# A change to a kernel

A Trainium2 kernel in Tile. Each change is traced through the code before it is run; then its result is given, and at the end why.

## The inputs

From the reference program:

~~~python
D_MODEL = 1024
BATCH = 1
SEQ = 1024
DEPTH = 2
CTX_LEN = 256
GRID_W = 64
NORM_EPS = 1e-6
D_MIX = D_MODEL
RG_WIDTH = D_MIX // 4
SSD_WIDTH = D_MIX // 4
DA_WIDTH = D_MIX - RG_WIDTH - SSD_WIDTH
RG_HEADS = 4
RG_BLOCK = RG_WIDTH // RG_HEADS
RG_CONV = 4
RG_C = 8.0
SSD_HEADDIM = 64
SSD_HEADS = SSD_WIDTH // SSD_HEADDIM
SSD_GROUPS = 2
SSD_STATE = 64
SSD_CONV = 4
SSD_CHUNK = 128
SSD_XBC = SSD_WIDTH + 2 * SSD_GROUPS * SSD_STATE
DA_HEADS = 4
DA_HEAD_DIM = DA_WIDTH // (2 * DA_HEADS)
DA_V_DIM = 2 * DA_HEAD_DIM
ROPE_BASE = 10000.0
Q_BLOCK = 128
D_FF = ((8 * D_MODEL + 3 * 256 - 1) // (3 * 256)) * 256
IN_SIZES = (RG_WIDTH, RG_WIDTH, SSD_WIDTH, SSD_XBC, 2 * SSD_HEADS, DA_WIDTH, DA_WIDTH, DA_HEADS * DA_V_DIM)
D_IN = sum(IN_SIZES)
IN_OFFSETS = tuple(int(v) for v in np.cumsum(IN_SIZES)[:-1])
kernel_name = "hybrid_rglru_ssd_diffattn_dit_block"
F32 = jnp.float32
~~~

The reference program's inputs, by name, type and shape:

~~~text
x: float32 [1, 1024, 1024]
c: float32 [1, 1024]
ctx: float32 [1, 256, 1024]
c_ctx: float32 [1024]
w_mod: float32 [2, 1024, 6144]
b_mod: float32 [2, 6144]
norm1_g: float32 [2, 1024]
w_in: float32 [2, 1024, 2824]
rg_conv_w: float32 [2, 4, 256]
rg_conv_b: float32 [2, 256]
rg_w_a: float32 [2, 2, 4, 64, 64]
rg_b_a: float32 [2, 2, 256]
rg_w_x: float32 [2, 2, 4, 64, 64]
rg_b_x: float32 [2, 2, 256]
rg_lambda: float32 [2, 2, 256]
ssd_conv_w: float32 [2, 4, 512]
ssd_conv_b: float32 [2, 512]
ssd_dt_bias: float32 [2, 2, 4]
ssd_a_log: float32 [2, 2, 4]
ssd_d: float32 [2, 4]
ssd_norm_g: float32 [2, 256]
da_lambda: float32 [2, 4, 64]
da_subln_g: float32 [2, 128]
w_out: float32 [2, 1024, 1024]
norm2_g: float32 [2, 1024]
w_gate: float32 [2, 1024, 2816]
w_up: float32 [2, 1024, 2816]
w_down: float32 [2, 2816, 1024]
final_norm_g: float32 [1024]
~~~

## The kernel

This version passes the check below. Parts that the changes do not touch are left out, as marked.

~~~python
import math
from contextlib import ExitStack
import concourse.bass as bass
import concourse.tile as tile
from concourse import mybir
from concourse._compat import with_exitstack
F32 = mybir.dt.float32
F32R = mybir.dt.float32r
AF = mybir.ActivationFunctionType
ALU = mybir.AluOpType
AX = mybir.AxisListType
P = 128
DM = 1024
KD = 8
NCX = 256
NLAT = 1024
T = NCX + NLAT
DEPTH = 2
DFF = 2816
# ... lines 20 to 25 stand in the diff
GAP = 3
LAT0 = NCX + GAP
PADW = NCX + GAP + NLAT + GAP
CVW = NCX + GAP + NLAT
SEGS = ((0, 0, 256), (256, LAT0, 512), (768, LAT0 + 512, 512))
R_BMOD, R_N1, R_N2, R_RCW, R_RCB, R_RBA, R_RBX, R_RLAM = 0, 48, 56, 64, 72, 74, 78, 82
R_SCW, R_SCB, R_SNG, R_SUB, NROW = 86, 102, 106, 108, 109
@with_exitstack
def kernel_body(ctx: ExitStack, tc: tile.TileContext, I, out, dbg=None):
    nc = tc.nc
    sy = nc.sync
# ... lines 37 to 40 left out
    const = ctx.enter_context(tc.tile_pool(name="const", bufs=1))
    wp = ctx.enter_context(tc.tile_pool(name="wp", bufs=1))
    tmp = ctx.enter_context(tc.tile_pool(name="tmp", bufs=6))
    uid = [0]
# ... lines 45 to 52 stand in the diff
        PS[0] = open_pool("ps", n, bass.MemoryType.PSUM)
    def close_banks():
        PS[0].release()
    def bank(shape):
        return PS[0].tile(shape, F32, tag="b", name=nm("b"))
    def t2k(shape, dt=F32):
        return tmp.tile(shape, dt, tag="t", name=nm("t"))
# ... lines 60 to 67 left out
    def split(hi, lo, src, lo_eng=None):
        act.copy(hi, src)
        (lo_eng or dve).tensor_tensor(lo, src, hi.bitcast(F32), ALU.subtract)
    def weave(dep, fill):
        need = 0
        for more in dep:
            need += more
            while need > 0:
                got = next(fill, None)
                if got is None:
                    break
                need -= got
    def run(gen):
        for _ in gen:
            pass
# ... lines 83 to 88 stand in the diff
            self.i = self.nd = self.ns = 0
        def add(self, parts, shape, eng=None, scale=None):
            self.specs.append((parts, shape, eng, scale))
        def dma(self):
            while self.nd < len(self.specs) and self.nd < self.ns + RAWB:
                parts, shape = self.specs[self.nd][:2]
                t = wp.tile(shape, F32, tag="raw", name=nm("wr"), bufs=RAWB)
                for dst, src in parts:
                    sy.dma_start(t if dst is None else t[dst], src)
                self.raw[self.nd] = t
                self.nd += 1
        def prepare(self, upto):
            while self.ns < min(upto, len(self.specs)):
                self.dma()
                _, shape, eng, scale = self.specs[self.ns]
                t = self.raw.pop(self.ns)
                hi = wp.tile(shape, F32R, tag="hi", name=nm("wh"), bufs=SPLB)
                lo = wp.tile(shape, F32R, tag="lo", name=nm("wl"), bufs=SPLB)
# ... lines 107 to 114 left out
        def get(self):
            self.prepare(self.i + 1)
            self.i += 1
            return self.out.pop(self.i - 1)
        def ahead(self, n=1):
            self.prepare(self.i + n)
    W = Weights()
    def cols(w, c0, n=P):
        return w[:, c0:c0 + n].rearrange("(k p) f -> p k f", p=P)
# ... lines 124 to 159 stand in the diff
    dve.memset(oh[:, 0, 0:64], 1.0)
# ... lines 161 to 215 stand in the diff
        act.activation(e, e, AF.Exp, scale=-1.0)
        dve.tensor_scalar(s, e, 2.0, None, ALU.add)
        dve.reciprocal(s, s)
        dve.tensor_tensor(s, s, e, ALU.mult)
        dve.tensor_tensor(s2, s, s, ALU.mult)
        dve.tensor_scalar(q, s2, 1.0 / 17, None, ALU.mult)
        for i in (15, 13, 11, 9, 7, 5, 3):
            dve.scalar_tensor_tensor(q, q, 1.0 / i, s2, ALU.add, ALU.mult)
# ... lines 224 to 248 stand in the diff
    cx = t2k([P, 16])
    dve.tensor_copy(cx, cps)
    cth = t2k([P, 16])
    act.activation(cth, cx, AF.Tanh, scale=0.5)
    dve.scalar_tensor_tensor(cth, cth, 1.0, cx, ALU.add, ALU.mult)
# ... lines 254 to 277 stand in the diff
        if k == 0:
            ADA[0] = PS[0].tile([P, 256], F32, tag="ada", name=nm("ada"), bufs=1)
        ps = ADA[0]
        for j in range(4):
            pe.matmul(ps[32 * j:32 * j + 32, :], cst[:, k, :], raw[:, j, :],
                      start=(k == 0), stop=(k == KD - 1), tile_position=(0, 32 * j))
# ... lines 284 to 302 left out
    def dram(shape, name):
        return tc.dram_tile(shape, F32, name=nm(name))
    def norm_add(acc, h, b, d):
        s0, n = BLK[b]
        if d == 0:
            act.activation(acc, h[:, d, s0:s0 + n], AF.Square)
        else:
# ... lines 310 to 339 stand in the diff
        return norm(h, b, lambda d: A1[l][:, v, d:d + 1], lambda d: sect(l, 0, b, d), x, acc, pl)
    def norm2(l, h, b, x, acc=None):
        v = 1 if b == "c" else 0
        return norm(h, b, lambda d: A2[l][:, v, d:d + 1], lambda d: sect(l, 3, b, d), x, acc)
    def new_x(xp, b):
        n = BLK[b][1]
        return (xp.tile([P, KD, n], F32R, tag="xh" + b, name=nm("xh")),
                xp.tile([P, KD, n], F32R, tag="xl" + b, name=nm("xl")))
    def proj(w, X, b):
        n = BLK[b][1]
        ps = bank([P, n])
# ... lines 351 to 354 left out
    def ptime(b):
        return BLK[b][1] * 24 * 0.417e-3
    def unit(X, blks, evac, done=None, ada=0):
# ... lines 358 to 366 left out
        act.activation(t, ps, AF.Tanh, scale=0.5)
        dve.scalar_tensor_tensor(dst, t, 1.0, ps, ALU.add, ALU.mult)
    for l in range(DEPTH):
        last = l == DEPTH - 1
# ... lines 371 to 386 left out
        for hd in range(4):
            wcol(w_in, C_K + hd * P, dve)
            wcol(w_in, C_Q + hd * P, None, 0.125)
        for b in ("ab" if last else "cab"):
            for d in range(KD):
                wcol(I["w_out"][l], d * P)
        for fp in range(NF // 2):
            for fi in range(2):
                wcol(I["w_gate"][l], (2 * fp + fi) * P)
                wcol(I["w_up"][l], (2 * fp + fi) * P)
# ... lines 397 to 422 stand in the diff
        half = par[l]["half"]
        ca = par[l]["ca"]
        ob = "ab" if last else "cab"
        mixD = [dram([P, T], "mix") for _ in range(8)]
        qD = [dram([P, T], "q") for _ in range(4)]
        kD = [dram([P, T], "k") for _ in range(4)]
# ... lines 429 to 438 stand in the diff
        for n_, s_ in (("raw", [P, 10, 8]), ("dt", [P, 10, 8]), ("a", [P, 10, 8]), ("ah", [P, 10, 8]), ("al", [P, 10, 8]),
# ... lines 440 to 448 stand in the diff
            pool.memset(pad[:, 2 + NCX:2 + NCX + GAP], 0.0)
            pool.memset(pad[:, PADW - 1:PADW], 0.0)
            def evac(b, ps):
                s0, n = BLK[b]
                o = 2 + (s0 if b == "c" else s0 + GAP)
# ... lines 454 to 461 left out
        RGS = {}
        def rgx_unit(ch):
            return conv_unit(lambda j: R_RCW + 2 * j + ch, R_RCB + ch, pt, lambda cv: RGS.__setitem__(("x", ch), cv), "xc")
        def rgg_unit(ch):
            G = rgt("G")
            RGS["g", ch] = G
            def evac(b, ps):
                s0, n = BLK[b]
                o = s0 if b == "c" else s0 + GAP
                act.activation(G[:, o:o + n], ps, AF.Gelu_apprx_tanh)
            return unit(X, ob, evac)
# ... lines 473 to 480 left out
        def z_unit(c2):
            def evac(b, ps):
                s0, n = BLK[b]
                zt = t2k([P, n])
                silu2(zt, ps)
                sy.dma_start(zD[:, c2, s0:s0 + n], zt)
            return unit(X, ob, evac)
        def rglru(ch):
            xc = RGS["x", ch]
            G = RGS["g", ch]
# ... lines 491 to 497 stand in the diff
                    bd[d, wi] = t
            H = []
            yield 4
            for d in range(2):
                R, IX, A, Q = rgt("R"), rgt("I"), rgt("A"), rgt("Q")
# ... lines 503 to 509 left out
                cc = 2 * d + ch
# ... lines 511 to 535 left out
        def v_half(hv):
            w4 = [W.get(), W.get()]
            n = 256 if hv else 264
            for j in range(10):
                b = "c" if j < 2 else ("a" if j < 6 else "b")
                o = j * P - BLK[b][0]
                ps = bank([P, n])
# ... lines 543 to 550 stand in the diff
                    dve.tensor_copy(dtp["raw"][:, j, :], ps[:, 256:264])
                else:
# ... lines 553 to 560 stand in the diff
        weave(rglru(0), f1 := lazy(*[(lambda c=c: xbc_unit(c)) for c in (2, 3, 0, 1)]))
# ... lines 562 to 568 stand in the diff
            def st(shape, tag, bufs=1, dt=F32, p=sp):
                return p.tile(shape, dt, tag=tag, name=nm(tag), bufs=bufs)
            dve.tensor_tensor(dtraw, dtraw, bc8[l][:, 0:1, :].to_broadcast([P, 10, 8]), ALU.add)
            softplus(dtv.rearrange("p j c -> p (j c)"), dtraw.rearrange("p j c -> p (j c)"), [P, 80])
            dve.tensor_tensor(adt, dtv, bc8[l][:, 1:2, :].to_broadcast([P, 10, 8]), ALU.mult)
            act.copy(adhr, adt)
            act.copy(adh, adhr.bitcast(F32))
# ... lines 576 to 589 stand in the diff
            pool.memset(Hent[64:128, 1, :], 0.0)
            XIN, XT, BWS, OTH = {}, {}, {}, {}
            def load_x(j):
                XIN[j] = st([P, 4, P], "xin", 4)
                sy.dma_start(XIN[j], xbcD[:, :, j * P:(j + 1) * P])
# ... lines 595 to 741 left out
        def qk_unit(hd, isq):
            dst = (qD if isq else kD)[hd]
            def evac(b, ps):
                s0, n = BLK[b]
                y = t2k([P, n])
                if b == "c":
                    act.copy(y, ps)
                else:
                    o = s0 - NCX
                    rt = t2k([P, n])
                    dve.stream_shuffle(rt, ps, [i ^ 16 for i in range(32)])
                    dve.tensor_tensor(y, ps, cosT[:, o:o + n], ALU.mult)
                    pool.tensor_tensor(rt, rt, sinT[:, o:o + n], ALU.mult)
# ... lines 755 to 761 stand in the diff
        sy.dma_start(cosT, I["k_rope"][:, 0, :])
# ... lines 763 to 806 stand in the diff
            return NCX if qb == 0 else T
# ... lines 808 to 847 stand in the diff
            if part == 0:
                HD["o", hd, qb] = bank([P, 256])
            op = HD["o", hd, qb]
# ... lines 851 to 906 stand in the diff
            s0, n = BLK[b]
            sy.dma_start(h[:, :, s0:s0 + n], hD[:, :, s0:s0 + n])
            mx = new_x(xp, b)
            for k in range(KD):
                mr = t2k([P, n])
# ... lines 912 to 914 left out
        def outproj(b, mx):
            s0, n = BLK[b]
            ACC[b] = None
            acc = None
# ... lines 919 to 929 stand in the diff
            mx = load_mix(b)
            g = outproj(b, mx)
            if pend is not None:
                next(g)
                weave(pend, g)
            run(g)
# ... lines 936 to 941 stand in the diff
                s0, n = BLK[b]
                g = proj(wg, X2, b)
                u = proj(wu, X2, b)
# ... lines 945 to 952 stand in the diff
                    adaln_step(96)
                yield 2 * ptime(b)
        def down(b, wd, acc=False):
# ... lines 956 to 972 stand in the diff
                g = gate_up(fi, ob)
                if pend is not None:
                    early = [next(g) for _ in range(len(ob) - 1)] if False else None
                    weave(pend, g_lim(g, len(ob) - 1))
                    pend = None
# ... lines 978 to 982 left out
            elif not last:
                X = {}
                for b in ob:
# ... lines 986 to 988 left out
                    run(g)
                    X[b] = new_x(xp, b)
                    if b == "c":
                        preload(LN_EXP)
                    pend = norm1(1, h, b, X[b], ACC[b])
# ... lines 994 to 999 stand in the diff
    gr = wp.tile([P, DM], F32, tag="raw", name=nm("gr"), bufs=RAWB)
    sy.dma_start(gr, I["final_norm_g"].partition_broadcast(P))
    for j in range(2, 10):
        ps2 = []
        ss = t2k([P, 4])
# ... lines 1005 to 1014 left out
        o = wp.tile([P, DM], F32, tag="hi" if j % 2 else "lo", name=nm("fo"), bufs=SPLB)
        for q in range(2):
            dve.scalar_tensor_tensor(o[:, 512 * q:512 * q + 512], ps2[q].rearrange("p a b -> p (a b)"), ss[:, 3:4],
                                     gr[:, 512 * q:512 * q + 512], ALU.mult, ALU.mult)
        sy.dma_start(out[0, (j - 2) * P:(j - 1) * P, :], o)
# ... lines 1020 to 1028 stand in the diff
def _shape_constants():
    import numpy as np
    f = np.float32
# ... lines 1032 to 1034 left out
    half = 32
# ... lines 1036 to 1043 left out
    rope = np.stack([np.concatenate([cos, cos]), np.concatenate([sin, sin])], axis=1)
# ... lines 1045 to 1063 left out
~~~

## The check

Each version is built for the chip and then run in the instruction-level simulator with its race detector on. The run must end, and the outputs must be finite and agree with the reference within bounds. A version can fail by a data race, a semaphore race, a deadlock, NaN or inf, wrong values, a read of memory that it has not written, or a refusal by the build. The simulator fills memory that was never written with NaN and refuses most reads of bytes that still belong to an earlier tile. Tile gives a tile its slot at its first write; tiles of one tag take their slots in the order in which the code first writes them, while other ready work may be reordered; a deadlock over slots is found when the kernel is built.

## Change 1, to the kernel above

~~~diff
--- before.py
+++ after.py
@@ -20,6 +20,7 @@
 NF = DFF // P
 EPS = 1e-6
 RAWB, SPLB, ADAB = 2, 3, 2
+TAILQ = 2
 BLK = {"c": (0, 256), "a": (256, 512), "b": (768, 512)}
 C_RGX, C_RGG, C_Z, C_XBC, C_DT, C_Q, C_K, C_V = 0, 256, 512, 768, 1280, 1288, 1800, 2312
 LN_EXP = "natural_log_exp_and_others"
@@ -45,8 +46,10 @@
     def nm(s):
         uid[0] += 1
         return f"{s}{uid[0]}"
-    def open_pool(name, bufs=1, space=None):
+    def open_pool(name, bufs=1, space=None, side=None):
         kw = {} if space is None else {"space": space}
+        if side is not None:
+            kw["side"] = side
         return tc.alloc_tile_pool(name=nm(name), bufs=bufs, reuse_waits="tile", **kw)
     PS = [None]
     def open_banks(n):
@@ -83,6 +86,15 @@
     def chain(*gens):
         for g in gens:
             yield from g
+    def alternate(*gens):
+        gens = list(gens)
+        while gens:
+            for g in list(gens):
+                got = next(g, None)
+                if got is None:
+                    gens.remove(g)
+                else:
+                    yield got
     class Weights:
         def __init__(self):
             self.specs, self.raw, self.out = [], {}, {}
@@ -124,36 +136,37 @@
     def preload(name):
         return tc.keep_in_program_order(act.preload_act_table_set(name))
     open_banks(7)
-    xp = open_pool("x")
-    hf = open_pool("hf")
+    hf = open_pool("hf", side="right")
     h = hf.tile([P, KD, T], F32, name=nm("h"))
+    st0 = open_pool("st0", side="right")
+    stx = open_pool("stx")
     XT0 = {}
     def load_in(i):
         src = I["ctx"][0, i * P:(i + 1) * P, :] if i < 2 else I["x"][0, (i - 2) * P:(i - 1) * P, :]
-        XT0[i] = wp.tile([P, DM], F32, tag=("hi", "lo")[i % 2], name=nm("xt"), bufs=SPLB)
+        XT0[i] = stx.tile([P, DM], F32, name=nm("xt"))
         sy.dma_start(XT0[i], src)
     def tr_in(i):
-        if i + 6 < 10:
-            load_in(i + 6)
         for q in range(2):
             ps = bank([P, 4, P])
             for j in range(4):
                 pe.transpose(ps[:, j, :], XT0[i][:, (4 * q + j) * P:(4 * q + j + 1) * P], ident)
             (dve.tensor_copy if q else act.copy)(h[:, 4 * q:4 * q + 4, i * P:(i + 1) * P], ps)
-    for i in range(4):
-        load_in(i)
+    load_in(0)
+    load_in(1)
     cr = const.tile([16, P], F32, name="cr")
+    ident = const.tile([P, P], F32, name="ident")
     act.dma_start(cr[0:8, :], I["c"].rearrange("o (k p) -> (o k) p", p=P))
     act.dma_start(cr[8:16, :], I["c_ctx"].rearrange("(k p) -> k p", p=P))
-    cm = const.tile([P, 4, P], F32, name="cm")
-    ident = const.tile([P, P], F32, name="ident")
     act.dma_start(ident, I["k_ident"])
-    act.dma_start(cm, I["k_masks"])
-    M_LE, M_GE, M_GT, M_LT = (cm[:, i, :] for i in range(4))
+    cm = const.tile([P, 2, P], F32, name="cm")
+    cm2 = t2k([P, 2, P])
+    act.dma_start(cm, I["k_masks"][:, 0:2, :])
+    act.dma_start(cm2, I["k_masks"][:, 2:4, :])
+    M_LE, M_GE = cm[:, 0, :], cm[:, 1, :]
     gtr = const.tile([P, P], F32R, name="gtr")
     ltr = const.tile([P, P], F32R, name="ltr")
     ohr = const.tile([P, 2, P], F32R, name="ohr")
-    oh = const.tile([P, 2, P], F32, name="oh")
+    oh = t2k([P, 2, P])
     ones = const.tile([P, P], F32, name="ones")
     epsc = const.tile([P, 1], F32, name="epsc")
     dve.memset(oh, 0.0)
@@ -161,55 +174,9 @@
     dve.memset(oh[:, 1, 64:128], 1.0)
     dve.memset(ones, 1.0)
     dve.memset(epsc, EPS)
-    act.copy(gtr, M_GT)
-    act.copy(ltr, M_LT)
+    act.copy(gtr, cm2[:, 0, :])
+    act.copy(ltr, cm2[:, 1, :])
     act.copy(ohr, oh)
-    prmT, bc8, dsk, nlam = [], [], [], []
-    for l in range(DEPTH):
-        pr = t2k([NROW, P])
-        def rows(r0, src):
-            n = src.shape[0]
-            act.dma_start(pr[r0:r0 + n, :], src)
-        rows(R_BMOD, I["b_mod"][l].rearrange("(r p) -> r p", p=P))
-        rows(R_N1, I["norm1_g"][l].rearrange("(r p) -> r p", p=P))
-        rows(R_N2, I["norm2_g"][l].rearrange("(r p) -> r p", p=P))
-        rows(R_RCW, I["rg_conv_w"][l].rearrange("j (r p) -> (j r) p", p=P))
-        rows(R_RCB, I["rg_conv_b"][l].rearrange("(r p) -> r p", p=P))
-        rows(R_RBA, I["rg_b_a"][l].rearrange("j (r p) -> (j r) p", p=P))
-        rows(R_RBX, I["rg_b_x"][l].rearrange("j (r p) -> (j r) p", p=P))
-        rows(R_RLAM, I["rg_lambda"][l].rearrange("j (r p) -> (j r) p", p=P))
-        rows(R_SCW, I["ssd_conv_w"][l].rearrange("j (r p) -> (j r) p", p=P))
-        rows(R_SCB, I["ssd_conv_b"][l].rearrange("(r p) -> r p", p=P))
-        rows(R_SNG, I["ssd_norm_g"][l].rearrange("(r p) -> r p", p=P))
-        rows(R_SUB, I["da_subln_g"][l].rearrange("(r p) -> r p", p=P))
-        ps = bank([P, P])
-        pe.transpose(ps[:, 0:NROW], pr, ident[0:NROW, 0:NROW])
-        t = const.tile([P, NROW], F32, name=nm("prm"))
-        dve.tensor_copy(t, ps[:, 0:NROW])
-        prmT.append(t)
-        b8 = const.tile([P, 2, 8], F32, name=nm("b8"))
-        act.dma_start(b8[:, 0, :], I["ssd_dt_bias"][l].rearrange("a h -> (a h)").partition_broadcast(P))
-        act.dma_start(b8[:, 1, :], I["ssd_a_log"][l].rearrange("a h -> (a h)").partition_broadcast(P))
-        act.activation(b8[:, 1, :], b8[:, 1, :], AF.Exp)
-        dve.tensor_scalar(b8[:, 1, :], b8[:, 1, :], -1.0, None, ALU.mult)
-        bc8.append(b8)
-        dk = const.tile([P, 2], F32, name=nm("dk"))
-        dsrc = I["ssd_d"][l].rearrange("(g h) -> h g", h=2)
-        for hh in range(2):
-            act.dma_start(dk[64 * hh:64 * hh + 64, :], dsrc[hh].partition_broadcast(64))
-        dsk.append(dk)
-        lam_init = 0.8 - 0.6 * math.exp(-0.3 * l)
-        lv = t2k([P, 4, 64])
-        act.dma_start(lv, I["da_lambda"][l].rearrange("a d -> (a d)").partition_broadcast(P).rearrange("p (a d) -> p a d", a=4))
-        lw = const.tile([P, 4], F32, name=nm("lw"))
-        pr2 = t2k([P, 2, 64])
-        dve.tensor_tensor(pr2[:, 0, :], lv[:, 0, :], lv[:, 1, :], ALU.mult)
-        dve.tensor_tensor(pr2[:, 1, :], lv[:, 2, :], lv[:, 3, :], ALU.mult)
-        dve.tensor_reduce(lw[:, 0:2], pr2, AX.X, ALU.add)
-        act.activation(lw[:, 0:2], lw[:, 0:2], AF.Exp)
-        dve.tensor_tensor(lw[:, 2:3], lw[:, 1:2], lw[:, 0:1], ALU.subtract)
-        dve.tensor_scalar(lw[:, 3:4], lw[:, 2:3], -lam_init, None, ALU.add)
-        nlam.append(lw[:, 3:4])
     def softplus(dst, x, shape):
         e, s, s2, q = (t2k(shape) for _ in range(4))
         dve.scalar_tensor_tensor(e, x, -1.0, x, ALU.mult, ALU.max)
@@ -224,25 +191,6 @@
         dve.scalar_tensor_tensor(q, q, 1.0, s, ALU.add, ALU.mult)
         dve.tensor_scalar(q, q, 2.0, None, ALU.mult)
         dve.scalar_tensor_tensor(dst, x, 0.0, q, ALU.max, ALU.add)
-    par = []
-    for l in range(DEPTH):
-        t = prmT[l]
-        d = {}
-        half = const.tile([P, NROW], F32, name=nm("hf"))
-        dve.tensor_scalar(half, t, 0.5, None, ALU.mult)
-        d["half"] = half
-        ca = const.tile([P, 2, 4], F32, name=nm("ca"))
-        nl = t2k([P, 4])
-        dve.tensor_scalar(nl, t[:, R_RLAM:R_RLAM + 4], -1.0, None, ALU.mult)
-        softplus(ca[:, 0, :], nl, [P, 4])
-        dve.tensor_scalar(ca[:, 1, :], ca[:, 0, :], 4.0, None, ALU.mult)
-        dve.tensor_scalar(ca[:, 0, :], ca[:, 0, :], -4.0, None, ALU.mult)
-        d["ca"] = ca
-        lam_init = 0.8 - 0.6 * math.exp(-0.3 * l)
-        gs = const.tile([P, 1], F32, name=nm("gs"))
-        dve.tensor_scalar(gs, t[:, R_SUB:R_SUB + 1], 1.0 - lam_init, None, ALU.mult)
-        d["gs"] = gs
-        par.append(d)
     cst = const.tile([P, KD, 32], F32, name="cst")
     cps = bank([P, 16])
     pe.transpose(cps, cr, ident[0:16, 0:16])
@@ -254,24 +202,25 @@
     dve.memset(cst, 0.0)
     for v in range(2):
         dve.tensor_scalar(cst[:, :, v:v + 1].rearrange("p k o -> p (k o)"), cth[:, 8 * v:8 * v + 8], 0.5, None, ALU.mult)
+    prmT, bc8, dsk, nlam = [], [], [], []
     modT = [const.tile([P, 2, 48], F32, name=nm("mod")) for _ in range(DEPTH)]
     A1 = [const.tile([P, 2, 8], F32, name=nm("A1")) for _ in range(DEPTH)]
     A2 = [const.tile([P, 2, 8], F32, name=nm("A2")) for _ in range(DEPTH)]
     ADA = {"dma": 0, "i": 0}
     ADA_STEPS = [(l, g, half, k) for l in range(DEPTH) for g in range(3) for half in range(2) for k in range(KD)]
-    def adaln_dma(upto):
+    def adaln_dma(upto, pl=None):
         while ADA["dma"] < min(upto, len(ADA_STEPS)):
             l, g, half, k = ADA_STEPS[ADA["dma"]]
-            t = wp.tile([P, 4, 256], F32, tag="ada", name=nm("aw"), bufs=ADAB)
+            t = (pl or wp).tile([P, 4, 256], F32, tag="ada", name=nm("aw"), bufs=12 if pl else ADAB)
             src = I["w_mod"][l][k * P:(k + 1) * P, 2048 * g:2048 * (g + 1)].rearrange("p (j n) -> p j n", j=4)
             sy.dma_start(t, src[:, :, 256 * half:256 * half + 256])
             ADA["w", ADA["dma"]] = t
             ADA["dma"] += 1
-    def adaln_step(upto):
+    def adaln_step(upto, pl=None):
         i = ADA["i"]
         if i >= upto:
             return
-        adaln_dma(i + ADAB)
+        adaln_dma(min(i + 12, 16) if pl else i + ADAB, pl)
         ADA["i"] += 1
         l, g, half, k = ADA_STEPS[i]
         raw = ADA.pop(("w", i))
@@ -310,30 +259,37 @@
             sq = t2k([P, n])
             act.activation(sq, h[:, d, s0:s0 + n], AF.Square)
             dve.tensor_tensor(acc, acc, sq, ALU.add)
-    def new_acc(b, pl=None):
-        tag = "nacc" if pl is None else "nacc" + b
-        return (pl or tmp).tile([P, BLK[b][1]], F32, tag=tag, name=nm("nacc"), bufs=1)
+    def new_acc(b):
+        return tmp.tile([P, BLK[b][1]], F32, tag="nacc", name=nm("nacc"), bufs=1)
     def norm(h, b, A, Sh, x, acc=None, pl=None):
         s0, n = BLK[b]
-        if acc is None:
-            acc = new_acc(b, pl)
-            for d in range(KD):
-                norm_add(acc, h, b, d)
-        yield 2.5
         ps = bank([P, n])
-        pe.matmul(ps, ones, acc, start=True, stop=True)
         if pl is None:
+            pe.matmul(ps, ones, acc, start=True, stop=True)
             rstd = tmp.tile([P, n], F32, tag="nrs", name=nm("nrs"), bufs=1)
         else:
-            rstd = acc
+            for d in range(KD):
+                sq = t2k([P, n])
+                act.activation(sq, h[:, d, s0:s0 + n], AF.Square)
+                pe.matmul(ps, ones, sq, start=(d == 0), stop=(d == KD - 1))
+            rstd = pl.tile([P, n], F32, name=nm("nrs")) if b == "b" else tmp.tile([P, n], F32, tag={"c": "nacc", "a": "nrs"}[b], name=nm("nrs"), bufs=1)
+            yield 0
         act.activation(rstd, ps, AF.Ln, scale=1.0 / DM, bias=epsc)
         act.activation(rstd, rstd, AF.Exp, scale=-0.5)
         yield 0
+        if callable(x):
+            x = x()
         for d in range(KD):
             t = t2k([P, n])
-            (dve if d % 3 == 1 else pool).tensor_tensor(t, h[:, d, s0:s0 + n], rstd, ALU.mult)
-            dve.tensor_scalar(t, t, A(d), Sh(d), ALU.mult, ALU.add)
-            split(x[0][:, d, :], x[1][:, d, :], t)
+            if d % 2:
+                dve.scalar_tensor_tensor(t, h[:, d, s0:s0 + n], A(d), rstd, ALU.mult, ALU.mult)
+                act.activation(x[0][:, d, :], t, AF.Identity, bias=Sh(d))
+                dve.scalar_tensor_tensor(x[1][:, d, :], t, Sh(d), x[0][:, d, :].bitcast(F32), ALU.add, ALU.subtract)
+            else:
+                pool.tensor_tensor(t, h[:, d, s0:s0 + n], rstd, ALU.mult)
+                act.activation(x[0][:, d, :], t, AF.Identity, scale=A(d), bias=Sh(d))
+                act.activation(t, t, AF.Identity, scale=A(d), bias=Sh(d))
+                dve.tensor_tensor(x[1][:, d, :], t, x[0][:, d, :].bitcast(F32), ALU.subtract)
             yield 1.2
     def norm1(l, h, b, x, acc=None, pl=None):
         v = 1 if b == "c" else 0
@@ -397,26 +353,107 @@
             for fi in range(2):
                 f = 2 * fp + fi
                 W.add([(None, I["w_down"][l][f * P:(f + 1) * P, :])], [P, DM])
-    for i in (4, 5):
+    hD = dram([P, KD, T], "hD")
+    prm_rows = [stx.tile([NROW, P], F32, name=nm("pr")) for _ in range(DEPTH)]
+    rows = ((R_BMOD, "b_mod", "(r p) -> r p"), (R_N1, "norm1_g", "(r p) -> r p"), (R_N2, "norm2_g", "(r p) -> r p"),
+            (R_RCW, "rg_conv_w", "j (r p) -> (j r) p"), (R_RCB, "rg_conv_b", "(r p) -> r p"),
+            (R_RBA, "rg_b_a", "j (r p) -> (j r) p"), (R_RBX, "rg_b_x", "j (r p) -> (j r) p"),
+            (R_RLAM, "rg_lambda", "j (r p) -> (j r) p"), (R_SCW, "ssd_conv_w", "j (r p) -> (j r) p"),
+            (R_SCB, "ssd_conv_b", "(r p) -> r p"), (R_SNG, "ssd_norm_g", "(r p) -> r p"), (R_SUB, "da_subln_g", "(r p) -> r p"))
+    small = [(l, *r) for l in range(DEPTH) for r in rows]
+    def load_row(n):
+        for _ in range(n):
+            if small:
+                l, r0, name, how = small.pop(0)
+                src = I[name][l].rearrange(how, p=P)
+                sy.dma_start(prm_rows[l][r0:r0 + src.shape[0], :], src)
+    for i in range(4):
+        adaln_dma(i + 1, stx)
+    for i in range(2, 6):
         load_in(i)
+        load_row(1)
+    for i in range(4, 12):
+        adaln_dma(i + 1, stx)
+        load_row(2)
+    def stats(b):
+        s0, n = BLK[b]
+        for i in range(s0 // P, (s0 + n) // P):
+            tr_in(i)
+        next(pend[b])
+        next(pend[b])
     preload(LN_EXP)
-    st0 = open_pool("st0")
-    X = {b: new_x(xp, b) for b in "cab"}
-    pend = {b: norm1(0, h, b, X[b], None, st0) for b in "cab"}
-    for i in range(10):
-        tr_in(i)
-        adaln_step(16)
-        if i > 3:
-            adaln_step(16)
-        if i in (1, 5, 9):
-            b = "cab"[(i - 1) // 4]
-            next(pend[b])
-            next(pend[b])
+    X = {}
+    pend = {b: norm1(0, h, b, lambda b=b: X[b], None, st0) for b in "cab"}
+    stats("c")
+    for _ in range(4):
+        adaln_step(16, stx)
+    stats("a")
+    for l in range(DEPTH):
+        ps = bank([P, P])
+        pe.transpose(ps[:, 0:NROW], prm_rows[l], ident[0:NROW, 0:NROW])
+        t = const.tile([P, NROW], F32, name=nm("prm"))
+        dve.tensor_copy(t, ps[:, 0:NROW])
+        prmT.append(t)
     while ADA["i"] < 16:
-        adaln_step(16)
-    hD = dram([P, KD, T], "hD")
+        adaln_step(16, stx)
+        if ADA["i"] == 8:
+            W.dma()
+            for i in range(6, 10):
+                load_in(i)
+                load_row(1)
+    W.ahead()
+    stats("b")
     sy.dma_start(hD, h)
-    pend = chain(pend["c"], pend["a"], pend["b"])
+    stx.release()
+    xp = open_pool("x")
+    for b in "cab":
+        X[b] = new_x(xp, b)
+    run(pend["c"])
+    run(pend["a"])
+    for l in range(DEPTH):
+        b8 = const.tile([P, 2, 8], F32, name=nm("b8"))
+        act.dma_start(b8[:, 0, :], I["ssd_dt_bias"][l].rearrange("a h -> (a h)").partition_broadcast(P))
+        act.dma_start(b8[:, 1, :], I["ssd_a_log"][l].rearrange("a h -> (a h)").partition_broadcast(P))
+        act.activation(b8[:, 1, :], b8[:, 1, :], AF.Exp)
+        dve.tensor_scalar(b8[:, 1, :], b8[:, 1, :], -1.0, None, ALU.mult)
+        bc8.append(b8)
+        dk = const.tile([P, 2], F32, name=nm("dk"))
+        dsrc = I["ssd_d"][l].rearrange("(g h) -> h g", h=2)
+        for hh in range(2):
+            act.dma_start(dk[64 * hh:64 * hh + 64, :], dsrc[hh].partition_broadcast(64))
+        dsk.append(dk)
+        lam_init = 0.8 - 0.6 * math.exp(-0.3 * l)
+        lv = t2k([P, 4, 64])
+        act.dma_start(lv, I["da_lambda"][l].rearrange("a d -> (a d)").partition_broadcast(P).rearrange("p (a d) -> p a d", a=4))
+        lw = const.tile([P, 4], F32, name=nm("lw"))
+        pr2 = t2k([P, 2, 64])
+        dve.tensor_tensor(pr2[:, 0, :], lv[:, 0, :], lv[:, 1, :], ALU.mult)
+        dve.tensor_tensor(pr2[:, 1, :], lv[:, 2, :], lv[:, 3, :], ALU.mult)
+        dve.tensor_reduce(lw[:, 0:2], pr2, AX.X, ALU.add)
+        act.activation(lw[:, 0:2], lw[:, 0:2], AF.Exp)
+        dve.tensor_tensor(lw[:, 2:3], lw[:, 1:2], lw[:, 0:1], ALU.subtract)
+        dve.tensor_scalar(lw[:, 3:4], lw[:, 2:3], -lam_init, None, ALU.add)
+        nlam.append(lw[:, 3:4])
+    par = []
+    for l in range(DEPTH):
+        t = prmT[l]
+        d = {}
+        half = const.tile([P, NROW], F32, name=nm("hf"))
+        dve.tensor_scalar(half, t, 0.5, None, ALU.mult)
+        d["half"] = half
+        ca = const.tile([P, 2, 4], F32, name=nm("ca"))
+        nl = t2k([P, 4])
+        dve.tensor_scalar(nl, t[:, R_RLAM:R_RLAM + 4], -1.0, None, ALU.mult)
+        softplus(ca[:, 0, :], nl, [P, 4])
+        dve.tensor_scalar(ca[:, 1, :], ca[:, 0, :], 4.0, None, ALU.mult)
+        dve.tensor_scalar(ca[:, 0, :], ca[:, 0, :], -4.0, None, ALU.mult)
+        d["ca"] = ca
+        lam_init = 0.8 - 0.6 * math.exp(-0.3 * l)
+        gs = const.tile([P, 1], F32, name=nm("gs"))
+        dve.tensor_scalar(gs, t[:, R_SUB:R_SUB + 1], 1.0 - lam_init, None, ALU.mult)
+        d["gs"] = gs
+        par.append(d)
+    pend = pend["b"]
     for l in range(DEPTH):
         last = l == DEPTH - 1
         pt = prmT[l]
@@ -429,10 +466,6 @@
         vD = dram([T, 512], "v")
         xbcD = dram([P, 4, T], "xbc")
         zD = dram([P, 2, T], "z")
-        run(pend)
-        if l == 0:
-            st0.release()
-        hf.release()
         dtp = {}
         ada0 = 48 if l == 0 else 0
         dtpool = open_pool("dt")
@@ -440,9 +473,9 @@
                        ("w", [P, 2, 10, 4]), ("dec", [P, 10, 4])):
             dtp[n_] = dtpool.tile(s_, F32, name=nm("dt" + n_))
         adhr = dtpool.tile([P, 10, 8], F32R, name=nm("adhr"))
-        rg = open_pool("rg")
+        rgp = [open_pool("rg0"), None]
         def rgt(tag, bufs=1, w=CVW):
-            return rg.tile([P, w], F32, tag=tag, name=nm(tag), bufs=bufs)
+            return rgp[0 if tag in ("pad", "xc", "G") else 1].tile([P, w], F32, tag=tag, name=nm(tag), bufs=bufs)
         def conv_unit(wcol, bcol, cw, then, tag="cv"):
             pad = rgt("pad", 1, PADW)
             pool.memset(pad[:, 0:2], 0.0)
@@ -491,7 +524,7 @@
             bd = {}
             for d in range(2):
                 for wi, wn in enumerate(("rg_w_a", "rg_w_x")):
-                    t = rg.tile([P, P], F32, name=nm("bd"), tag=f"bd{d}{wi}")
+                    t = rgt(f"bd{d}{wi}", 1, P)
                     pool.memset(t, 0.0)
                     for hh in range(2):
                         sy.dma_start(t[64 * hh:64 * hh + 64, 64 * hh:64 * hh + 64], I[wn][l, d, 2 * ch + hh])
@@ -543,8 +576,7 @@
                 for k in range(KD):
                     mm3(ps, X[b][0][:, k, o:o + P], X[b][1][:, k, o:o + P],
                         w4[k // 4][0][:, k % 4, :], w4[k // 4][1][:, k % 4, :], k == 0, k == KD - 1)
-                if j in (2, 5):
-                    W.ahead(j // 3 + 1)
+                W.ahead()
                 vt = t2k([P, 256])
                 act.copy(vt, ps[:, 0:256])
                 if hv == 0:
@@ -553,8 +585,13 @@
                     adaln_step(ada0)
                 sy.dma_start(vD[j * P:(j + 1) * P, 256 * hv:256 * hv + 256], vt)
                 yield 2.65
-        run(rgx_unit(0))
-        run(rgg_unit(0))
+        u = alternate(rgx_unit(0), rgg_unit(0))
+        weave(pend, g_lim(u, 4))
+        run(u)
+        if l == 0:
+            st0.release()
+        hf.release()
+        rgp[1] = open_pool("rg1")
         def lazy(*fs):
             for f in fs:
                 yield from f()
@@ -562,7 +599,7 @@
         run(f1)
         run(rgx_unit(1))
         run(rgg_unit(1))
-        weave(rglru(1), f2 := lazy(lambda: v_half(0), lambda: z_unit(0)))
+        weave(rglru(1), f2 := lazy(lambda: v_half(0), lambda: z_unit(0), lambda: z_unit(1)))
         run(f2)
         dtraw, dtv, adt, adh, adl, wdt, dec = (dtp[k] for k in ("raw", "dt", "a", "ah", "al", "w", "dec"))
         def ssd(sp):
@@ -576,14 +613,14 @@
             dve.tensor_tensor(adl, adt, adh, ALU.subtract)
             yield 5
             pw = bank([P, 2, 10, 4])
-            pe.matmul(pw[:, 0], M_GT, adt[:, :, 0:4], start=True, stop=True)
-            pe.matmul(pw[:, 1], M_LT, adt[:, :, 4:8], start=True, stop=True)
+            pe.matmul(pw[:, 0], gtr.bitcast(F32), adt[:, :, 0:4], start=True, stop=True)
+            pe.matmul(pw[:, 1], ltr.bitcast(F32), adt[:, :, 4:8], start=True, stop=True)
             act.activation(wdt, pw, AF.Exp)
             for d in range(2):
                 dve.tensor_tensor(wdt[:, d], wdt[:, d], dtv[:, :, 4 * d:4 * d + 4], ALU.mult)
             pd = bank([P, 10, 4])
-            pe.matmul(pd, oh[:, 0, :], adt[:, :, 0:4], start=True, stop=False)
-            pe.matmul(pd, oh[:, 1, :], adt[:, :, 4:8], start=False, stop=True)
+            pe.matmul(pd, ohr.bitcast(F32)[:, 0, :], adt[:, :, 0:4], start=True, stop=False)
+            pe.matmul(pd, ohr.bitcast(F32)[:, 1, :], adt[:, :, 4:8], start=False, stop=True)
             act.activation(dec, pd, AF.Exp)
             Hent = st([P, 10, 256], "He")
             pool.memset(Hent[0:64, 0, :], 0.0)
@@ -755,7 +792,8 @@
                     dve.tensor_tensor(y, y, rt, ALU.add)
                 sy.dma_start(dst[:, s0:s0 + n], y)
             yield from unit(X, "ab" if (isq and last) else "cab", evac, None, ada0)
-        rg.release()
+        rgp[1].release()
+        rgp[0].release()
         rope = open_pool("rope")
         cosT = rope.tile([P, NLAT], F32, name=nm("cos"))
         sinT = rope.tile([P, NLAT], F32, name=nm("sin"))
@@ -763,44 +801,45 @@
         sy.dma_start(sinT, I["k_rope"][:, 1, :])
         sp = open_pool("ssd")
         preload(LN_EXP)
-        f3 = lazy(lambda: z_unit(1), lambda: v_half(1), *[(lambda a=a, q=q: qk_unit(a, q)) for a in range(4) for q in (False, True)])
+        qk_units = [(lambda a=a, q=q: qk_unit(a, q)) for a in range(4) for q in (False, True)]
+        f3 = lazy(lambda: v_half(1), *qk_units[:-TAILQ])
         weave(ssd(sp), f3)
         run(f3)
         sp.release()
-        rope.release()
-        dtpool.release()
-        xp.release()
-        close_banks()
-        at = open_pool("att")
-        sps = open_pool("sps", 2, bass.MemoryType.PSUM)
-        open_banks(2)
-        def att(shape, tag, bufs=1, dt=F32):
-            return at.tile(shape, dt, tag=tag, name=nm(tag), bufs=bufs)
+        at0 = open_pool("att0", side="right")
+        AT = {}
+        def att(shape, tag, bufs=1, dt=F32, pl=None):
+            return (pl or AT[1]).tile(shape, dt, tag=tag, name=nm(tag), bufs=bufs)
+        AT[0] = at0
         HD = {}
         def prep(hd):
             q0 = NCX if last else 0
             def load_k():
-                kr = att([P, 2, T], "raw")
+                kr = att([P, 2, T], "raw", pl=at0)
                 src = kD[hd].rearrange("(c p) t -> p c t", p=64)
                 sy.dma_start(kr[0:64], src)
                 sy.dma_start(kr[64:128], src)
-                HD[hd] = dict(kr=kr, kh=att([P, 2, T], "kh", 2, F32R), kl=att([P, 2, T], "kl", 2, F32R))
+                HD[hd] = dict(kr=kr, kh=att([P, 2, T], "kh", 1, F32R, AT[hd % 2]), kl=att([P, 2, T], "kl", 1, F32R, AT[hd % 2]))
             def split_k(c):
                 split(HD[hd]["kh"][:, c, :], HD[hd]["kl"][:, c, :], HD[hd]["kr"][:, c, :], pool)
             def load_q():
-                qr = att([P, 2, T], "raw")
+                qr = att([P, 2, T], "raw", pl=at0)
                 src = qD[hd][:, q0:T].rearrange("(c p) t -> p c t", p=64)
                 sy.dma_start(qr[0:64, :, q0:T], src)
                 sy.dma_start(qr[64:128, :, q0:T], src)
-                vt = att([P, 10, P], "v", 2)
+                vt = att([P, 10, P], "v", 1, F32, AT[hd % 2])
                 sy.dma_start(vt, vD[:, hd * P:(hd + 1) * P].rearrange("(j p) d -> p j d", p=P))
-                HD[hd].update(qr=qr, vt=vt, qs=att([P, 2, T], "qs", 2, F32R))
+                HD[hd].update(qr=qr, vt=vt, qs=att([P, 2, T], "qs", 1, F32R, AT[hd % 2]))
             def split_q(c):
                 qr, qs = HD[hd]["qr"], HD[hd]["qs"]
                 act.copy(qs[:, c, q0:T], qr[:, c, q0:T])
                 pool.tensor_tensor(qs[64:128, c, q0:T], qr[64:128, c, q0:T], qs[64:128, c, q0:T].bitcast(F32), ALU.subtract)
             return [load_k, lambda: split_k(0), lambda: split_k(1), load_q, lambda: split_q(0), lambda: split_q(1)]
-        units = [(hd, qb, qt) for hd in range(4) for qb in range(1 if last else 0, 5) for qt in range(2)]
+        units = []
+        for hd in range(4):
+            units += [(hd, qb, qt) for qb in range(1, 5) for qt in range(2)]
+            if not last:
+                units.append((hd, 0, 1))
         per = len(units) // 4
         U = {}
         def nkey(qb):
@@ -808,40 +847,55 @@
         def qk(i, c):
             hd, qb, qt = units[i]
             D = HD[hd]
-            tq = qb * 256 + qt * P
             nk = nkey(qb)
-            s = sps.tile([P, nk], F32, tag="s", name=nm("s"))
-            for k0 in range(0, nk, 512):
-                n = min(512, nk - k0)
-                pe.matmul(s[:, k0:k0 + n], D["qs"][:, c, tq:tq + P], D["kh"][:, c, k0:k0 + n], start=True, stop=False)
-                pe.matmul(s[:, k0:k0 + n], D["qs"][:, c, tq:tq + P], D["kl"][:, c, k0:k0 + n], start=False, stop=True)
             if c == 0:
-                U[i] = dict(m=att([P, 2], "m", 3), l=att([P, 2], "l", 3), p=[])
+                U[i] = dict(m=att([P, 4], "m", 3), l=att([P, 4], "l", 3), p=[])
             u = U[i]
-            dve.tensor_reduce(u["m"][:, c:c + 1], s, AX.X, ALU.max, negate=True)
-            p = att([P, nk], "p", 6)
-            act.activation(p, s, AF.Exp, bias=u["m"][:, c:c + 1], accum_out=u["l"][:, c:c + 1])
-            u["p"].append(p)
+            if qb == 0:
+                if c == 1:
+                    return
+                parts = [(t, cc, t * P) for t in range(2) for cc in range(2)]
+            else:
+                parts = [(qt, c, qb * 256 + qt * P)]
+            n = len(parts)
+            s = sps.tile([P, n, nk], F32, tag="s", name=nm("s"))
+            for a, (_, cc, tq) in enumerate(parts):
+                for k0 in range(0, nk, 512):
+                    w = min(512, nk - k0)
+                    pe.matmul(s[:, a, k0:k0 + w], D["qs"][:, cc, tq:tq + P], D["kh"][:, cc, k0:k0 + w], start=True, stop=False)
+                    pe.matmul(s[:, a, k0:k0 + w], D["qs"][:, cc, tq:tq + P], D["kl"][:, cc, k0:k0 + w], start=False, stop=True)
+            dve.tensor_reduce(u["m"][:, c:c + n], s, AX.X, ALU.max, negate=True)
+            pt_ = {cc: att([P, n // 2 * nk if n > 1 else nk], *(("p1", 3) if cc else ("p0", 4))) for cc in {cc for _, cc, _ in parts}}
+            for a, (_, cc, _) in enumerate(parts):
+                p = pt_[cc][:, a // 2 * nk:(a // 2 + 1) * nk]
+                act.activation(p, s[:, a, :], AF.Exp, bias=u["m"][:, c + a:c + a + 1], accum_out=u["l"][:, c + a:c + a + 1])
+                u["p"].append(p)
+        def weigh(i):
+            u = U[i]
+            n = len(u["p"])
+            dve.reciprocal(u["l"][:, 0:n], u["l"][:, 0:n])
+            for a in range(1, n, 2):
+                p = u["p"][a]
+                pool.tensor_scalar(p, p, u["l"][:, a:a + 1], nlam[l], ALU.mult, ALU.mult)
         def combine(i):
             u = U[i]
-            p0, p1 = u["p"]
-            dve.reciprocal(u["l"], u["l"])
-            dve.tensor_tensor(u["l"][:, 1:2], u["l"][:, 1:2], nlam[l], ALU.mult)
-            pool.tensor_scalar(p1, p1, u["l"][:, 1:2], 1.0, ALU.mult, ALU.mult)
-            dve.scalar_tensor_tensor(p0, p0, u["l"][:, 0:1], p1, ALU.mult, ALU.add)
+            for a in range(0, len(u["p"]), 2):
+                p0, p1 = u["p"][a:a + 2]
+                dve.scalar_tensor_tensor(p0, p0, u["l"][:, a:a + 1], p1, ALU.mult, ALU.add)
         def trans(i, g):
             hd, qb, qt = units[i]
             nch = nkey(qb) // P
             j0, j1 = 4 * g, min(4 * g + 4, nch)
             if j0 >= nch:
                 return
-            if qt == 0 and g == 0:
+            if (qt == 0 or qb == 0) and g == 0:
                 HD["w", hd, qb] = att([P, 10, 256], "wT", 2)
             wT = HD["w", hd, qb]
-            ps = bank([P, j1 - j0, P])
-            for j in range(j0, j1):
-                pe.transpose(ps[:, j - j0, :], U[i]["p"][0][:, j * P:(j + 1) * P], ident)
-            (dve.tensor_copy if g == 2 else act.copy)(wT[:, j0:j1, qt * P:(qt + 1) * P], ps)
+            for t, p in zip((0, 1) if qb == 0 else (qt,), U[i]["p"][0::2]):
+                ps = bank([P, j1 - j0, P])
+                for j in range(j0, j1):
+                    pe.transpose(ps[:, j - j0, :], p[:, j * P:(j + 1) * P], ident)
+                (dve.tensor_copy if g == 2 else act.copy)(wT[:, j0:j1, t * P:(t + 1) * P], ps)
         def pv(i, part):
             hd, qb, _ = units[i]
             nch = nkey(qb) // P
@@ -851,56 +905,84 @@
             for j in range(nch // 2 * part, nch // 2 * (part + 1)):
                 pe.matmul(op, HD[hd]["vt"][:, j, :], HD["w", hd, qb][:, j, :], start=(j == 0), stop=(j == nch - 1))
             if part == 1:
-                o = t2k([P, 256])
+                o = att([P, 256], "o", 3)
                 dve.tensor_copy(o, op)
-                sq = t2k([P, 256])
+                HD["o", hd, qb] = o
+        def subln(i, part):
+            hd, qb, _ = units[i]
+            o = HD["o", hd, qb]
+            if part == 0:
+                sq = att([P, 256], "sq", 2)
                 pool.tensor_tensor(sq, o, o, ALU.mult)
-                HD["o", hd, qb] = (o, sq)
-        def subln(i):
-            hd, qb, _ = units[i]
-            o, sq = HD["o", hd, qb]
-            sp_ = bank([P, 256])
-            pe.matmul(sp_, ones, sq, start=True, stop=True)
-            rs = t2k([P, 256])
-            act.activation(rs, sp_, AF.Ln, scale=1.0 / P, bias=epsc)
-            act.activation(rs, rs, AF.Exp, scale=-0.5)
+                HD["s", hd, qb] = sq
+                return
+            if part == 1:
+                sp_ = bank([P, 256])
+                pe.matmul(sp_, ones, HD["s", hd, qb], start=True, stop=True)
+                rs = att([P, 256], "rs", 2)
+                act.activation(rs, sp_, AF.Ln, scale=1.0 / P, bias=epsc)
+                act.activation(rs, rs, AF.Exp, scale=-0.5)
+                HD["r", hd, qb] = rs
+                return
+            rs = HD["r", hd, qb]
             dve.scalar_tensor_tensor(o, o, par[l]["gs"], rs, ALU.mult, ALU.mult)
             sy.dma_start(mixD[4 + hd][:, qb * 256:(qb + 1) * 256], o)
-        for f in prep(0):
+        todo = prep(0)
+        for _ in lazy(*qk_units[-TAILQ:]):
+            if todo:
+                todo.pop(0)()
+        for f in todo:
             f()
+        rope.release()
+        dtpool.release()
+        xp.release()
+        close_banks()
+        AT[1] = open_pool("att1")
+        sps = open_pool("sps", 2, bass.MemoryType.PSUM)
+        open_banks(2)
+        preload(LN_EXP)
         todo = []
         nu = len(units)
-        for s in range(nu + 5):
+        def isu(i):
+            return 0 <= i < nu
+        def second(i):
+            return isu(i) and units[i][2] == 1
+        for s in range(nu + 7):
             if s < nu and s % per == 0 and units[s][0] < 3:
                 todo = prep(units[s][0] + 1)
-            isu = lambda i: 0 <= i < nu
-            second = lambda i: isu(i) and units[i][2] == 1
-            if second(s - 4):
-                subln(s - 4)
-            if isu(s - 2):
-                trans(s - 2, 0)
+            if isu(s - 3):
+                trans(s - 3, 0)
+            if isu(s - 1):
+                weigh(s - 1)
+            if second(s - 5):
+                subln(s - 5, 0)
             if isu(s):
                 qk(s, 0)
-            if isu(s - 1):
-                combine(s - 1)
             if isu(s - 2):
-                trans(s - 2, 1)
-            if second(s - 3):
-                pv(s - 3, 0)
+                combine(s - 2)
+            if isu(s - 3):
+                trans(s - 3, 1)
+            if second(s - 4):
+                pv(s - 4, 0)
             if isu(s):
                 qk(s, 1)
-            if isu(s - 2):
-                trans(s - 2, 2)
-            if second(s - 3):
-                pv(s - 3, 1)
+            if isu(s - 3):
+                trans(s - 3, 2)
+            if second(s - 4):
+                pv(s - 4, 1)
+            if second(s - 5):
+                subln(s - 5, 1)
+            if second(s - 6):
+                subln(s - 6, 2)
             if todo:
                 todo.pop(0)()
-        at.release()
+        AT[1].release()
+        at0.release()
         close_banks()
         sps.release()
         open_banks(7)
         xp = open_pool("x")
-        hf = open_pool("hf")
+        hf = open_pool("hf", side="right")
         h = hf.tile([P, KD, T], F32, name=nm("h"))
         ACC = {}
         def load_mix(b):
@@ -919,11 +1001,11 @@
             for d in range(KD):
                 w = W.get()
                 ps = proj(w, mx, b)
+                yield ptime(b)
                 dve.scalar_tensor_tensor(h[:, d, s0:s0 + n], ps, sect(l, 2, b, d), h[:, d, s0:s0 + n], ALU.mult, ALU.add)
                 if acc is None:
                     acc = ACC[b] = new_acc(b)
                 norm_add(acc, h, b, d)
-                yield ptime(b)
         X2 = {}
         pend = None
         for b in ob:
@@ -936,6 +1018,7 @@
             X2[b] = new_x(xp, b)
             pend = norm2(l, h, b, X2[b], ACC[b])
         hid = {}
+        hp = open_pool("hid", side="right")
         def gate_up(fi, blks):
             wg, wu = W.get(), W.get()
             for b in blks:
@@ -945,8 +1028,8 @@
                 s = t2k([P, n])
                 silu2(s, g)
                 dve.scalar_tensor_tensor(s, s, 0.5, u, ALU.mult, ALU.mult)
-                hh = hf.tile([P, n], F32R, tag=f"hh{fi}{b}", name=nm("hh"))
-                hl = hf.tile([P, n], F32R, tag=f"hl{fi}{b}", name=nm("hl"))
+                hh = hp.tile([P, n], F32R, tag=f"hh{fi}{b}", name=nm("hh"))
+                hl = hp.tile([P, n], F32R, tag=f"hl{fi}{b}", name=nm("hl"))
                 split(hh, hl, s)
                 hid[fi, b] = (hh, hl)
                 if not last:
@@ -956,17 +1039,17 @@
             s0, n = BLK[b]
             for d in range(KD):
                 ps = bank([P, n])
-                if d in (2, 5):
-                    W.ahead(d // 3 + 1)
+                if d == 2:
+                    W.ahead()
                 for fi in range(2):
                     mm3(ps, wd[fi][0][:, d * P:(d + 1) * P], wd[fi][1][:, d * P:(d + 1) * P],
                         hid[fi, b][0], hid[fi, b][1], fi == 0, fi == 1)
+                yield ptime(b) / 4
                 dve.scalar_tensor_tensor(h[:, d, s0:s0 + n], ps, sect(l, 5, b, d), h[:, d, s0:s0 + n], ALU.mult, ALU.add)
                 if acc:
                     if d == 0:
                         ACC[b] = new_acc(b)
                     norm_add(ACC[b], h, b, d)
-                yield ptime(b) / 4
         for fp in range(NF // 2):
             end = fp == NF // 2 - 1
             for fi in range(2):
@@ -994,6 +1077,7 @@
             else:
                 for b in ob:
                     run(down(b, wd))
+        hp.release()
         if not last:
             hD = dram([P, KD, T], "hD")
             sy.dma_start(hD, h)
@@ -1020,9 +1104,23 @@
     hf.release()
     xp.release()
     close_banks()
+    in_order(tc, ("Pool",))
+def in_order(tc, engines):
+    info = mybir.DependencyInfo(mybir.DependencyClass.NoSync, mybir.DependencyReason.DATA)
+    prev = {}
+    for i in list(tc.nc.cur_bb.bb.instructions):
+        e = str(i.engine).split(".")[-1]
+        if e not in engines or "Tile" in type(i).__name__:
+            continue
+        if e in prev:
+            tc.add_manual_dep(i, prev[e], info, reason="program order")
+        prev[e] = i.name
 def g_lim(g, n):
     for _ in range(n):
-        yield next(g)
+        got = next(g, None)
+        if got is None:
+            return
+        yield got
 _INS = ['x', 'c', 'ctx', 'c_ctx', 'w_mod', 'b_mod', 'norm1_g', 'w_in', 'rg_conv_w', 'rg_conv_b', 'rg_w_a', 'rg_b_a',
         'rg_w_x', 'rg_b_x', 'rg_lambda', 'ssd_conv_w', 'ssd_conv_b', 'ssd_dt_bias', 'ssd_a_log', 'ssd_d',
         'ssd_norm_g', 'da_lambda', 'da_subln_g', 'w_out', 'norm2_g', 'w_gate', 'w_up', 'w_down', 'final_norm_g']
~~~

### Trace

1. Hunks in order.
- `TAILQ`, `open_pool(side=)`, `alternate`: no memory of their own.
- Head: `hf` and `st0` move to the right side. `stx` holds ten `xt` tiles; `cm` shrinks, and `cm2` and `oh` become "t" tiles. The early parameter block and `par` go.
- `adaln_dma/step(pl)`: "ada" in `stx` with 12 slots.
- `norm`: square sums go through PE, Identity activations, `x()` made lazily.
- New prologue: `prm_rows`, `load_row`, `stats`, transposes into `prmT`, then `b8`, `dk`, `lw`, `par`.
- Layer start: `rg0`/`rg1`, `alternate`, later release of `hf`; `z_unit(1)` moves; `gtr`, `ltr`, `ohr` replace masks.
- Attention: `at0`/`att1`, merged `qb == 0` unit, `weigh`, three-part `subln`, a pipeline one trip longer.
- `outproj` and `down` yield earlier; `hp` pool; `in_order` on Pool; `g_lim` ends on None.

2. Head constants. `cm2` is DMAed whole in two columns of masks, and `gtr`/`ltr` copy from it; `oh` is memset, then copied to `ohr`. Later `ohr.bitcast(F32)` holds 0 and 1, as do the masks presumably written before, so rounding to F32R costs nothing. Writers precede readers.

3. "ada" slots. Tiles 0 to 11 fill twelve slots. Step i=1 asks for `min(13, 16)`, so tile 12 takes slot 0 after step 0 read it; step 4 brings tile 15 into slot 3, read by step 3. No wait points forward. After step 15 `ADA["dma"]` is 16 and `wp` takes over.

4. `prm_rows`, by counting. `rows` has the entries BMOD, N1, N2, RCW, RCB, RBA, RBX, RLAM, SCW, SCB, SNG, SUB: 12. `small` has 24, layer 0 first. Who writes each before the transpose?
- `for i in range(2, 6): load_in(i); load_row(1)`: 4 rows popped, total 4.
- `for i in range(4, 12): adaln_dma(i + 1, stx); load_row(2)`: 16 more, total 20.
- The third call sits in `while ADA["i"] < 16`, under `if ADA["i"] == 8`, with `for i in range(6, 10)`: 4 more, total 24.

5. Where does the transpose stand among these? After `stats("c")`, four `adaln_step(16, stx)` calls (i becomes 4) and `stats("a")`, the code runs `for l in range(DEPTH): ... pe.transpose(ps[:, 0:NROW], prm_rows[l], ident[0:NROW, 0:NROW])`. Only after it does the `while` begin, at i=4; the `== 8` branch comes four steps later. So at the transposes 20 entries are loaded.
Layer 0 has all 12. Layer 1 has entries 12 to 19, that is BMOD through RLAM, rows 0 to 85. SCW (86 to 101), SCB (102 to 105), SNG (106, 107) and SUB (108) of layer 1 have no writer traced yet.

6. Could anything close this? Could `stats` or `tr_in` call `load_row`? `stats` calls `tr_in` and `next(pend[b])` only; `tr_in` transposes and copies; `norm` loads nothing. Could `adaln_step` do it? Its printed head calls `adaln_dma` only, and `load_row` is defined after it, called in three printed places. Could Tile order the later DMA ahead of the transpose? Dependencies follow traced order: the DMA is a write after a read, so it waits for the transpose. Could the tile hold older useful bytes? `prm_rows[1]` is its own fresh tile in `stx`; nothing memsets it. The operand is the whole `[NROW, P]` tile, so partitions 86 to 108 are read. The transpose for l=1 therefore reads 23 partitions that were never written, on every schedule.

7. The consequence. The simulator holds NaN there. The Trainium skill's TensorE page describes the transpose as a matmul of the data against an identity, and those rows are part of the data. `dve.tensor_copy(t, ps[:, 0:NROW])` copies the columns to `prmT[1]`, and layer 1's SSD convolution, norm gain and `gs` use them. The read itself comes first.

8. Remaining places: `norm`. With `pl`, the first `next` runs the squares and matmuls to `yield 0`, the second runs Ln and Exp; `X[b]` exists before `run(pend["c"])`. Without `pl`, `acc` comes from `ACC[b]`, set by `outproj` or `down`. `next(g)` now stops after `proj`, so the pending norm reads the old "nacc" before the new one is written.

9. Attention slots. `p0` with 4: tile i is written at trip i and last read by `trans(i, 2)` at trip i+3, while `qk(i+3, 0)` has a fourth. `p1` with 3 spans i to i+2. Head 2's `v` goes to `at0` at trip per+3, when `load_q` is popped at the trip's end, after `pv(per-1, 1)` of head 0. `kh` is rewritten at per+1, after the last `qk` of head 0. In the merged unit, a=0..3 fill `p` in the order p0, p1, p0, p1, as `combine` and `trans` index it. Scores take 5120 bytes, three banks; two slots plus two "b" banks make eight.

10. Attention space. `att1`: 30720 + 5120 + 20480 + 15360 + 20480 + 7168 + 192 = 99520. `at0`: 46080. `wp`: eight slots of 4224 plus 8192 = 41984. `tmp`: 16384. Visible constants: about 8864. The sum is 212832 against about 208 KiB. It fits narrowly; left-out lines could add to it, so this stays a possibility only.

11. `in_order` chains Pool instructions along traced order, which agrees with data edges and slot order, so it adds no cycle seen here.

12. Forecast. The certain fault is the transpose of `prm_rows[1]` with rows 86 to 108 unwritten, four row loads being traced too late. It happens in the prologue, ahead of any attention question. It should show as a read of never-written memory, NaN downstream being the second face of it; a build refusal on space is only possible.

Verdict before the run: it reads memory that it has not written, or goes out of bounds (chance of passing: 4 in 100).

### Result

The version produced NaN or inf.

~~~text
NonfiniteError: b76_334 has 2944 nan elements, 21.100917431192663%
~~~

## Trying a fix

Steps 4 to 6 found this fault. In b76_334, 2944 NaN of 21.1009 percent means 13952 elements, the 128 by 109 view `ps[:, 0:NROW]`; 2944 is 128 times 23, the unwritten rows 86 to 108 of `prm_rows[1]`. All 24 row loads must be traced before the transposes.

~~~diff
--- before.py
+++ after.py
@@ -372,5 +372,5 @@
     for i in range(2, 6):
         load_in(i)
-        load_row(1)
+        load_row(2)
     for i in range(4, 12):
         adaln_dma(i + 1, stx)
@@ -401,5 +401,4 @@
             for i in range(6, 10):
                 load_in(i)
-                load_row(1)
     W.ahead()
     stats("b")
~~~

The first loop now pops 8 rows and the second 16, so all 24 are traced before either transpose, and the late call has nothing left to load. No tile, slot or byte of space is added, and the build already went through. The remaining risk is a second fault in the layers that the NaN stopped short of, such as a race or wrong values in attention or in left-out lines. Chance of passing: 80 in 100.

The patched version passed the check.

The pass confirms the count of row loads and shows no second fault within the check; the patched version was not run on a chip. The patch cures the fault, since both transposes now read tiles whose rows all have traced writers. It gives up only the placement of four row loads beside the late `load_in` calls. The two hunks were run together, and the removed call would have found `small` empty.

## Why change 1 failed

The deciding rule is the simulator's stated one: memory that was never written holds NaN. A load traced after a read cannot supply that read. Before the change each layer loaded its `pr` through `rows(...)` in the same loop pass, just ahead of its transpose, so no load could be late.

A chip would be harmed too (not run): the late DMAs reach `prm_rows[1]`, but `prmT[1]` is never copied again, so layer 1 would use leftover bytes for its SSD convolution and norm gains.

The trace in hindsight. The cause was right, and steps 4 and 5 decided it; the run of the patched version bears them out.

Two steps are false. Step 1 called the attention pipeline "one trip longer", but `range(nu + 5)` became `range(nu + 7)`, which is two trips longer. Step 12 said "It should show as a read of never-written memory"; the check reported a `NonfiniteError`, which the step had ranked second.

Step 10's 212832 bytes against about 208 KiB recounts. That sum takes the 4224-byte weight slots from `n = 256 if hv else 264`, as the specs are left out. Step 2 rested on the guess "presumably". The first run got past the build, so the space doubt of step 10 and a slot deadlock at build are settled. The patched version keeps the same tight pools.

To carry over. When loads are spread over a prologue by a counter or a popped list, count how many have been issued in traced order at the point of the first whole-tile read, for every layer.
